# A change to a kernel

A Trainium2 kernel in raw Bass. Each change is traced through the code before it is run; then its result is given, and at the end why.

## The inputs

From the reference program:

~~~python
D_MODEL = 1024
BATCH = 1
SEQ = 512
DEPTH = 2
CHUNK = 64
Q_BLOCK = 128
A_WIDTH = D_MODEL // 2
A_HEADS = 4
A_DK = A_WIDTH // A_HEADS
A_DV = A_WIDTH // A_HEADS
B_WIDTH = D_MODEL - A_WIDTH
B_HEADS = 4
B_HEAD_DIM = B_WIDTH // (2 * B_HEADS)
EVEN_IN = 4 * A_WIDTH + 3 * B_WIDTH
C_HEADS = 16
C_HEAD_DIM = D_MODEL // C_HEADS
ODD_IN = 4 * D_MODEL + C_HEADS
D_FF = -(-8 * D_MODEL // (3 * 256)) * 256
N_EVEN = (DEPTH + 1) // 2
N_ODD = DEPTH // 2
ALPHA = (2 * DEPTH) ** 0.25
BETA = (8 * DEPTH) ** -0.25
MASK_VALUE = -1e30
kernel_name = "hybrid_hgrn2_diffattn_fox_deepnorm"
F32 = jnp.float32
_drawn_inputs = setup_inputs
def setup_inputs(seed: int = 0) -> dict:
    key = jax.random.key(seed)
    ks = jax.random.split(key, 21)
    nrm = lambda k, shape, s: jax.random.normal(k, shape, F32) * s
    d_in = D_MODEL ** -0.5
    return {
        "x": nrm(ks[0], (BATCH, SEQ, D_MODEL), 1.0),
        "even_w_in": nrm(ks[1], (N_EVEN, D_MODEL, EVEN_IN), d_in),
        "even_w_out": nrm(ks[2], (N_EVEN, D_MODEL, D_MODEL), d_in * BETA),
        "hgrn_lb_logits": nrm(ks[3], (N_EVEN, A_WIDTH), 0.1),
        "diff_lq1": nrm(ks[4], (N_EVEN, B_HEAD_DIM), 0.1),
        "diff_lk1": nrm(ks[5], (N_EVEN, B_HEAD_DIM), 0.1),
        "diff_lq2": nrm(ks[6], (N_EVEN, B_HEAD_DIM), 0.1),
        "diff_lk2": nrm(ks[7], (N_EVEN, B_HEAD_DIM), 0.1),
        "hgrn_norm_g": 1.0 + nrm(ks[8], (N_EVEN, A_DV), 0.02),
        "diff_norm_g": 1.0 + nrm(ks[9], (N_EVEN, 2 * B_HEAD_DIM), 0.02),
        "fox_w_in": nrm(ks[10], (N_ODD, D_MODEL, ODD_IN), d_in),
        "fox_w_out": nrm(ks[11], (N_ODD, D_MODEL, D_MODEL), d_in * BETA),
        "fox_b_f": 2.0 + nrm(ks[12], (N_ODD, C_HEADS), 0.1),
        "fox_qnorm_g": 1.0 + nrm(ks[13], (N_ODD, C_HEAD_DIM), 0.02),
        "fox_knorm_g": 1.0 + nrm(ks[14], (N_ODD, C_HEAD_DIM), 0.02),
        "ffn_w1": nrm(ks[15], (DEPTH, D_MODEL, 2 * D_FF), d_in),
        "ffn_w2": nrm(ks[16], (DEPTH, D_FF, D_MODEL), D_FF ** -0.5 * BETA),
        "ln1_g": 1.0 + nrm(ks[17], (DEPTH, D_MODEL), 0.02),
        "ln1_b": nrm(ks[18], (DEPTH, D_MODEL), 0.02),
        "ln2_g": 1.0 + nrm(ks[19], (DEPTH, D_MODEL), 0.02),
        "ln2_b": nrm(ks[20], (DEPTH, D_MODEL), 0.02),
    }
def setup_inputs(seed=0):
    import zlib
    import numpy as np
    out = dict(_drawn_inputs(seed))
    spreads = {}
    factors = {'diff_lq1': 3.054,
     'diff_lk1': 8.0,
     'diff_lq2': 8.0,
     'diff_lk2': 3.491,
     'hgrn_norm_g': 8.0,
     'diff_norm_g': 8.0,
     'fox_b_f': 64.0,
     'fox_qnorm_g': 8.0,
     'fox_knorm_g': 8.0}
    for name, (base, spread) in spreads.items():
        noise = np.random.default_rng([zlib.crc32(name.encode()), seed]).standard_normal(out[name].shape)
        drawn = base * np.exp(spread * noise) if base else spread * noise
        out[name] = __import__('jax').numpy.asarray(drawn.astype(out[name].dtype))
    for name, factor in factors.items():
        out[name] = (out[name] * factor).astype(out[name].dtype)
    return out
~~~

## The kernel

This version passes the check below. Parts that the changes do not touch are left out, as marked.

~~~python
import math
from contextlib import ExitStack
import concourse.bass as bass
from concourse import mybir
F32 = mybir.dt.float32
F32R = mybir.dt.float32r
BF16 = mybir.dt.bfloat16
U16 = mybir.dt.uint16
ALU = mybir.AluOpType
ACT = mybir.ActivationFunctionType
AX_X = mybir.AxisListType.X
P = 128
D = 1024
TS = 512
NT = TS // P
KD = D // P
DEPTH = 2
AH = 4
FH = 16
HD = 64
# ... lines 21 to 35 left out
PAIRS = FH // 2
# ... lines 37 to 39 left out
def weight_chunks(w):
# ... lines 41 to 46 left out
    def heads_major(stage, m, i, k0):
        rows = m[k0 * P:(k0 + KD // 2) * P, :].rearrange("(k p) n -> p k n", p=P)
# ... lines 49 to 97 left out
def build(nc, w, out):
# ... lines 99 to 102 left out
    with ExitStack() as ctx:
# ... lines 104 to 123 left out
        ident_bf = place("ident_bf", [P], BF16, 2)
        fox_mask = place("fox_mask", [P], BF16, 2)
        diff_mask = place("diff_mask", [P], BF16, 2)
        level_mask = place("level_mask", [len(LEVELS), P], BF16, 2)
        small = place("small", [48], F32, 4)
        eps_ln = place("eps_ln", [8], F32, 4)
        pick = place("pick", [FH], BF16, 2)
# ... lines 131 to 166 left out
        qk, e = take("qk", [2, 2, 2, TS], F32, 0)
# ... lines 168 to 173 left out
        p_fox, e = take("p_fox", [3, 2, TS], F32, e)
# ... lines 175 to 181 left out
        c_rows = at("c_rows", [P, TS], BF16, arena + 4 * e)
# ... lines 183 to 186 left out
        banks = ctx.enter_context(nc.psum_tensor("banks", [P, 8, 512], F32))
        psum = [banks[:, b, :] for b in range(8)]
        def sem(name):
            return ctx.enter_context(nc.semaphore(name))
# ... lines 191 to 200 left out
        act_step, dve_step = sem("act_step"), sem("dve_step")
        T_hi, T_lo = sem("T_hi"), sem("T_lo")
        S = {}
# ... lines 204 to 206 left out
        named("zeros", "norm_done", "o_ready", "up_lo", "fox_lo", "first_in", "first_hi", "first_lo", "oe_normed", "oe_z", "oe_hi", "oe_lo", "od_hi", "od_lo", "var_ready", "root_ready", "silu_done", "h_hi", "h_lo", "h_mul",
# ... lines 208 to 211 left out
              "fmax", "fexp", "fnorm", "fpT_a", "fpT_b", "c_split", "c_in", "o_gated", "o_hi", "o_lo")
        chunk_used = {}
        PAIR = {(t, t): t for t in range(NT)} | {(0, 1): 4, (2, 3): 5, (0, 2): 6, (0, 3): 7, (1, 2): 8, (1, 3): 9}
        uses, bank_count, last = {}, [0] * 8, [None] * 8
# ... lines 216 to 218 left out
        consts = [(masks_f32, w["c_masks"]),
# ... lines 220 to 225 left out
                  (gains[0:FH, 6:7], w["fox_b_f"].rearrange("o d -> d o")),
                  (gains[0:FH, 2:4], w["c_ones"][0:FH, :]),
# ... lines 228 to 230 left out
        lam_loads = [(lam_rows[:, i * HD:(i + 1) * HD], w[n][0:1, :].to_broadcast([P, HD]))
                     for i, n in enumerate(("diff_lq1", "diff_lk1", "diff_lq2", "diff_lk2"))]
# ... lines 233 to 253 left out
        for i, (c, p) in enumerate(mixed):
# ... lines 255 to 286 left out
                else:
                    out += [(c, p) for c in cs for p in range(PIECES)]
            return out
        F_UNITS = PAIRS * NT
        fox_steps = [(piece, None) for piece in pieces_of(FOX_LEAD)]
        for j, part in enumerate(FOX_PARTS):
            share = [[2, 1] * 4, [2, 1] * 4, [2] * 4 + [1] * 4, [2] * 6 + [0] * 2][j]
            between = pieces_of(part)
            for i, n in enumerate(share):
                mine, between = between[:n], between[n:]
# ... lines 297 to 303 stand in the diff
            c, p = fox_steps[i][0]
            stage = chunks[c][0]
            if stage[3] != "h" or c != stage_chunks[stage][1]:
                return None
            j = int(stage[4])
            return j, p, j * NT + p
        def values_at(i):
            if not 0 <= i < len(fox_steps) or fox_steps[i][0] is None:
                return None
            c, p = fox_steps[i][0]
            stage = chunks[c][0]
            return (stage, p) if stage[3] == "v" and stage_chunks[stage][-1] == c else None
        def gate_at(i):
            if not 0 <= i < len(fox_steps) or fox_steps[i][0] is None:
# ... lines 318 to 323 left out
        def first_step(stage, n=0):
            return [i for i, (piece, _) in enumerate(fox_steps) if piece and piece[0] == stage_chunks[stage][n]][0]
# ... lines 326 to 357 left out
        for at, (c, p) in enumerate(mixed):
# ... lines 359 to 388 left out
        def h_buf(j):
            return psum[4 + j % 2]
        @block.tensor
        def _(pe):
            mm = nc.tensor.matmul
            def open_bank(key, bank, reader):
                if last[bank]:
                    who, count = last[bank]
                    pe.wait_ge(freed[who][bank], count)
                read_count[reader][bank] += 1
                bank_count[bank] += 1
                last[bank] = (reader, read_count[reader][bank])
                uses[key] = (bank, bank_count[bank], reader)
                return psum[bank]
            def close_bank(key, ins):
                ins.then_inc(bank_full[uses[key][0]], 1)
            def used_with_bank(c, key):
                chunk_used[c] = (bank_full[uses[key][0]], uses[key][1])
# ... lines 407 to 416 left out
            def products(acc, l_hi, l_lo, r_hi, r_lo, first, final):
                mm(acc, l_hi, r_lo, start=first, stop=False)
                mm(acc, l_lo, r_hi, start=False, stop=False)
                return mm(acc, l_hi, r_hi, start=False, stop=final)
# ... lines 421 to 423 left out
            def feature_chunk(c, reader):
                stage, _, _ = chunks[c]
                weights_in(c)
                for j, key in enumerate(groups_of(c)):
                    acc = open_bank(key, next_gemm_bank(), reader)
# ... lines 429 to 434 left out
                    close_bank(key, ins)
# ... lines 436 to 438 left out
            def token_chunk(c, reader, src_hi, src_lo, k_base, first, final, width=512, places=None):
# ... lines 440 to 445 left out
                for t in range(NT):
                    key = (stage, t) if not isinstance(final, tuple) else (*final, t)
                    if first:
                        open_bank((stage, "acc", t, c), places[t] if places else next_gemm_bank(), reader)
                        acc_bank[t] = uses[(stage, "acc", t, c)]
                    acc = psum[acc_bank[t][0]][:, 0:width]
                    for k in range(nk):
# ... lines 453 to 455 left out
                        ins = products(acc, src_hi[:, k_base + k, tok], src_lo[:, k_base + k, tok],
                                       hi(c, k * width, width), lo(c, k * width, width),
                                       first and k == 0, bool(final) and k == nk - 1)
                    if final:
                        uses[key] = acc_bank[t]
                        close_bank(key, ins)
# ... lines 462 to 540 left out
            def even_out():
# ... lines 542 to 544 left out
                accs = (6, 7, 3, 0)
# ... lines 546 to 557 left out
                def first(t):
# ... lines 559 to 616 left out
            def fox_out():
# ... lines 618 to 620 left out
                def first(t):
# ... lines 622 to 758 left out
            def opening_chunk(c):
# ... lines 760 to 785 left out
                for j, key in enumerate(keys):
# ... lines 787 to 791 left out
                    close_bank(key, quarter(j, 1, 4))
# ... lines 793 to 796 left out
            def unit_products(u):
                kind, h, n = units[u]
                if kind in MM:
                    acc = open_bank(("unit", u), 4 + nth((*MM, "value"), u) % 4, "dve")
                    pe.wait_ge(S["decayed"], nth(MM, u) + 1)
                k, q = kT[:, h, :], qT[:, h, :]
                if kind == "diag":
                    for t in range(NT):
                        tok = slice(t * P, (t + 1) * P)
                        ins = mm(acc[:, tok], k[:, tok], q[:, tok], start=True, stop=True)
                if kind == "level":
                    z = 2 ** n
                    for t in range(NT):
                        tok = slice(t * P, (t + 1) * P)
                        ins = mm(halves(acc[:, tok], z)[:, :, 1, :], k[:, tok], halves(q[:, tok], z)[:, :, 1, :],
                                 start=True, stop=True)
                if kind == "near":
                    for i, t in enumerate((0, 2)):
                        ins = mm(acc[:, i * P:(i + 1) * P], k[:, t * P:(t + 1) * P], q[:, (t + 1) * P:(t + 2) * P],
                                 start=True, stop=True)
                if kind == "far":
                    for t in range(2):
                        ins = mm(acc[:, 2 * t * P:2 * (t + 1) * P], k[:, t * P:(t + 1) * P], q[:, 2 * P:4 * P],
                                 start=True, stop=True)
                if kind in MM:
                    close_bank(("unit", u), ins)
                if kind == "value":
                    acc = open_bank(("value", h), 4 + nth((*MM, "value"), u) % 4, "act")
                    pe.wait_ge(S["merge_done"], nth(MM, unit_of("far", h)) + 1)
                    pe.wait_ge(S["i_done"], NT)
                    for t in range(NT):
                        for s in range(t + 1):
                            ins = mm(acc[:, t * P:(t + 1) * P], scT[:, h % 2, PAIR[(s, t)], :],
                                     iv[:, s, h * P:(h + 1) * P], start=s == 0, stop=s == t)
                    close_bank(("value", h), ins)
# ... lines 832 to 849 left out
            def recurrent_out():
                c, places = chunk_at("out0"), (0, 1, 4, 5)
                weights_in(c)
                for t in range(NT):
                    key, tok = ("out0", "acc", t, c), slice(t * P, (t + 1) * P)
                    open_bank(key, places[t], "dve")
                    acc_bank[t] = uses[key]
                    for k0 in (0, 2):
                        pe.wait_ge(S["oe_hi"], k0 + 2)
                        pe.wait_ge(S["oe_lo"], k0 + 2)
                        for k in (k0, k0 + 1):
                            ins = products(psum[places[t]][:, :], o_hi_e[:, k, tok], o_lo_e[:, k, tok],
# ... lines 862 to 866 left out
            def turn_gated(h):
                pe.wait_ge(S["oe_normed"], NT)
                acc = open_bank(("oe", h), uses[("a_g", h)][0], "dve")
                for t in range(NT):
                    ins = nc.tensor.transpose(acc[:, t * P:(t + 1) * P], o_even[:, t, h * P:(h + 1) * P], ident[:, :])
                close_bank(("oe", h), ins)
            def diff_values(u):
# ... lines 874 to 877 left out
                bank = uses[("a_g", 2)][0] if u == SPARE_BANK_UNIT else 7 if u == N - 1 else 3
                acc = open_bank(("diff", u), bank, "dve")
                for j in range(i + 1):
                    ins = mm(acc[:, 0:P], pT_diff[:, u % 2, j * P:(j + 1) * P], bv[:, j, h * P:(h + 1) * P],
                             start=j == 0, stop=j == i)
                close_bank(("diff", u), ins)
            def map_scores(u):
                h, i = u // NT, u % NT
                n = (i + 1) * P
                maps = [open_bank(("score", u, m), 4 + 2 * (u % 2) + m, "act") for m in range(2)]
                for m, acc in enumerate(maps):
                    rows = slice(m * HD, (m + 1) * HD)
                    mm(acc[:, 0:n], bqT[rows, h, i * P:(i + 1) * P], bkT[rows, h, 0:n], start=True, stop=False)
            def map_masks(u):
                n = (u % NT + 1) * P
                for m in range(2):
                    b = 4 + 2 * (u % 2) + m
                    close_bank(("score", u, m), mm(psum[b][:, n - P:n], ident_bf[:, :], diff_mask[:, :],
                                                   start=False, stop=True))
            for s in range(N + 2):
# ... lines 898 to 909 left out
                if 2 <= s < N + 2:
# ... lines 911 to 913 left out
                    acc = open_bank(("pT", u), 2, "act")
# ... lines 915 to 917 left out
                    close_bank(("pT", u), ins)
# ... lines 919 to 927 left out
                if gate_of(s, 1) is not None and gate_of(s, 1) < AH - 1:
# ... lines 929 to 931 left out
            def turn_heads(j, t, n):
                pe.wait_ge(S["qn_done"], n + 1)
                key = ("heads", n)
                acc = open_bank(key, 3, "act")
                for i in range(4):
                    ins = nc.tensor.transpose(acc[:, i * P:(i + 1) * P], qn[:, n % 2, i * P:(i + 1) * P], ident[:, :])
                close_bank(key, ins)
            def pair_scores(s):
                pair, i = s // NT, s % NT
                j, n = s // PART_UNITS, (i + 1) * P
                if s == 0:
                    pe.wait_ge(S["c_in"], 16 * 6)
# ... lines 944 to 962 stand in the diff
                    acc = open_bank(("fT", u, m), 3 + m, ("act", "dve")[m])
                    for j in range(u % NT + 1):
                        ins = nc.tensor.transpose(acc[:, j * P:(j + 1) * P], p_fox[:, u % 3, m, j * P:(j + 1) * P],
                                                  ident[:, :])
                    close_bank(("fT", u, m), ins)
            def pair_values(u):
                pair, i = u // NT, u % NT
                pe.wait_ge(S["fpT_a"], u + 1)
                pe.wait_ge(S["fpT_b"], u + 1)
                bank = 5 if u == F_UNITS - 1 else 2
                if i == 0 or pair == PAIRS - 1:
                    open_bank(("fv", u), bank, "dve")
                else:
                    bank_count[2] += 1
                    uses[("fv", u)] = (2, bank_count[2], "dve")
                tok = slice(i * P, (i + 1) * P)
                for j in range(i + 1):
                    for m in range(2):
                        h = 2 * pair + m
                        ins = mm(psum[bank][m * HD:(m + 1) * HD, tok], v_all[:, j, h * HD:(h + 1) * HD],
                                 pT_fox[:, u % 2, m, j * P:(j + 1) * P], start=j == 0, stop=j == i)
                close_bank(("fv", u), ins)
            def values_of(s):
                if s >= F_UNITS - 1:
# ... lines 987 to 989 left out
            for i, (piece, s) in enumerate(fox_steps):
# ... lines 991 to 1001 left out
                    next(running[stage])
                if heads_at(i - TURN_LAG):
                    turn_heads(*heads_at(i - TURN_LAG))
                if s is None:
                    continue
                if F_UNITS - 2 <= s < F_UNITS + 2:
                    if s == F_UNITS - 2:
                        for gen in running.values():
                            drain(gen)
# ... lines 1011 to 1021 stand in the diff
                    for u in values_of(s):
                        pair_values(u)
            gemm_banks[0] = 4
            fox_out()
            swiglu(1)
        @block.sync
        def _(sp):
            def load(c, which=slice(None)):
                if c >= RAW:
                    sp.wait_ge(lo_ready, c - RAW + 1)
                for off, src, a, b, *pitch in chunks[c][1][which]:
# ... lines 1033 to 1036 left out
                    first = c == 0 and off == 0
                    sp.dma_start(dst, src).then_inc(S["first_in"] if first else w_loaded[c % RAW], 16)
# ... lines 1039 to 1052 left out
            def ffn_rows(l):
                sp.wait_ge(*chunk_used[stage_chunks[f"down{l}"][6]])
                for i, name in enumerate(("ln2_g", "ln2_b")):
                    sp.dma_start(rows_ffn[:, i, :], w[name][l:l + 1, :].to_broadcast([P, D])).then_inc(rows_in[l], 16)
            for c in range(2, len(chunks)):
                if c == stage_chunks["down0"][-1] + 1:
                    ffn_rows(0)
                for l in range(DEPTH):
                    if c == chunk_at(("out0", "up1")[l]):
# ... lines 1062 to 1064 left out
                        else:
                            sp.wait_ge(S["fexp"], F_UNITS)
                        for i, name in enumerate(("ln1_g", "ln1_b")):
                            sp.dma_start(norm_rows[2 * l][:, i, :], w[name][l:l + 1, :].to_broadcast([P, D])
                                         ).then_inc(rows_in[l], 16)
                if c == chunk_at("foxh1", 1) + 1:
                    sp.wait_ge(S["c_split"], 1)
                    for k in range(3):
                        sp.dma_start(c_rows[k * FH:(k + 1) * FH, :], c_parts[0:FH, k, :]).then_inc(S["c_in"], 16)
# ... lines 1074 to 1083 left out
        def _(pool):
            for c, (_, _, size) in enumerate(chunks):
# ... lines 1086 to 1108 left out
        def reader_of(eng, counts):
            def full(key):
                bank, n, _ = uses[key]
                eng.wait_ge(bank_full[bank], n)
                return psum[bank]
            def chain(ins, s):
                ins.then_inc(s, 1)
                counts[id(s)] = counts.get(id(s), 0) + 1
                eng.wait_ge(s, counts[id(s)])
            return full, chain
        @block.scalar
        def _(act):
            counts = {}
            full, chain = reader_of(act, counts)
            step = lambda ins: chain(ins, act_step)
            release = lambda ins, key: chain(ins, freed["act"][uses[key][0]])
            fn = nc.scalar.activation
# ... lines 1126 to 1128 left out
            for c, (_, loads, _) in enumerate(chunks):
                loaded[c % RAW] += 16 * (len(loads) if c else 1)
                need.append(loaded[c % RAW])
            def hi_upto(n):
                while rounded[0] < min(n, len(chunks)):
# ... lines 1134 to 1138 left out
                    chain(fn(w_hi[c % RING][:, 0:size], w_raw[c % RAW][:, 0:size], ACT.Copy), hi_ready)
                    rounded[0] += 1
            def split_hi(tag, t, rounds=(0, 1)):
                for r in rounds:
                    acc = full((tag, t, r))
                    dst = xT_hi[:, 4 * r:4 * r + 4, t * P:(t + 1) * P]
                    src = acc[:, :].rearrange("p (k n) -> p k n", k=4)
                    if tag == "o0":
                        chain(fn(dst, src, ACT.Copy, scale=gains[:, 1:2]), S["od_hi"])
                    else:
                        chain(fn(dst, src, ACT.Copy), T_hi)
            def root(dst, src, arg_sem, n, done, scale=1.0, bias=0.0):
                act.wait_ge(arg_sem, n)
                step(fn(dst, src, ACT.Ln, scale=scale, bias=bias))
                chain(fn(dst, dst, ACT.Exp, scale=-0.5), done)
            def evac(key, dst, src_fn, func=ACT.Copy, scale=1.0):
                acc = full(key)
                release(fn(dst, src_fn(acc), func, scale=scale), key)
# ... lines 1157 to 1159 left out
            chain(fn(w_hi[0][:, 0:half], w_raw[0][:, 0:half], ACT.Copy), S["first_hi"])
# ... lines 1161 to 1165 left out
            chain(fn(w_hi[0][:, half:SLOT], w_raw[0][:, half:SLOT], ACT.Copy), hi_ready)
# ... lines 1167 to 1171 left out
            chain(fn(small[:, 0:2], small[:, 0:2], ACT.Exp), S["lam_exp"])
            chain(fn(small[:, 16:20], small[:, 16:20], ACT.Exp), S["lam_exp"])
# ... lines 1174 to 1182 left out
            def unit_act(u):
                kind, h, n = units[u]
                if kind == "value":
                    acc = full(("value", h))
                    release(fn(o_even[:, :, h * P:(h + 1) * P], acc[:, :].rearrange("p (t n) -> p t n", t=NT),
                               ACT.Copy), ("value", h))
                    for t in range(NT):
                        chain(fn(junk[:, :], o_even[:, t, h * P:(h + 1) * P], ACT.Square,
# ... lines 1191 to 1223 left out
            for s in range(N + 4):
# ... lines 1225 to 1241 left out
                if s < N:
# ... lines 1243 to 1248 left out
                    if s >= 3:
                        bank, cnt, _ = uses[("pT", s - 3)]
                        act.wait_ge(bank_full[bank], cnt)
                    for m in range(2):
                        act.wait_ge(S["max_done"], s + 1)
                        key = ("score", s, m)
                        acc = full(key)
                        c = 24 + 4 * (s % 2) + m
                        ins = fn(p_map[:, s % 3, m, 0:n], acc[:, 0:n], ACT.Exp, bias=small[:, c:c + 1],
                                 accum_out=small[:, c + 2:c + 3])
                        release(ins, key)
# ... lines 1260 to 1263 left out
                if h is not None:
                    chain(fn(a_gate[:, h, :], full(("a_g", h))[:, :], ACT.Tanh, scale=0.5), S["gate_done"])
# ... lines 1266 to 1308 left out
            def ln_root(step_n, t):
                root(stats[:, t, 14:15], stats[:, t, 13:14], S["ln_arg"], step_n * NT + t + 1, S["ln_done"],
                     bias=eps_ln[:, 0:1])
# ... lines 1312 to 1326 left out
            def swiglu_act(l):
                for j, c in enumerate(stage_chunks[f"up{l}"]):
                    hi_upto(c + 2)
                    acc = full((f"up{l}", j, 0))
                    release(fn(silu_buf(j), acc[:, :], ACT.Silu), (f"up{l}", j, 0))
                    act.sem_inc(S["silu_done"], 1)
                    hi_upto(c + 3)
                    if j >= 1:
                        act.wait_ge(S["h_mul"], l * NF + j)
                        chain(fn(hT_hi[:, j - 1, :], h_buf(j - 1), ACT.Copy), S["h_hi"])
                act.wait_ge(S["h_mul"], l * NF + NF)
                chain(fn(hT_hi[:, NF - 1, :], h_buf(NF - 1), ACT.Copy), S["h_hi"])
# ... lines 1339 to 1343 left out
            def out_hi(f, tok=slice(0, TS), n=0):
                act.wait_ge(S["o_gated"], f + n + 1)
                dst = o_hi4[:, f, tok] if f < 4 else xT_hi[:, f, tok]
                chain(fn(dst, oT[:, f, tok], ACT.Copy, scale=0.5), S["o_hi"])
            def prob_copy(u):
                n = (u % NT + 1) * P
                acc = full(("fT", u, 0))
                if u >= 2:
                    full(("fv", u - 2))
                release(fn(pT_fox[:, u % 2, 0, 0:n], acc[:, 0:n], ACT.Copy), ("fT", u, 0))
                act.sem_inc(S["fpT_a"], 1)
            def turned_heads(j, t, n):
                acc = full(("heads", n))
                for part in range(2):
                    dst = qk[:, j % 2, part, :, t * P:(t + 1) * P]
                    src = acc[:, 256 * part:256 * (part + 1)].rearrange("p (k n) -> p k n", k=2)
                    ins = fn(dst, src, ACT.Copy, scale=gains[:, 4 + part:5 + part])
                    if part == 0:
                        step(ins)
                release(ins, ("heads", n))
                act.sem_inc(S["qk_done"], 1)
            for i, (piece, s) in enumerate(fox_steps):
# ... lines 1366 to 1372 left out
                if heads_at(i - 1):
# ... lines 1374 to 1377 left out
                    chain(fn(sq[:, :], q_raw[:, n % 2, :], ACT.Square), S["sq_done"])
# ... lines 1379 to 1386 left out
                if i == 2 * NT:
                    act.wait_ge(S["f_arg"], 1)
                    step(fn(gate_T[0:FH, 1, :], gate_T[0:FH, 1, :], ACT.Exp))
                if i == 2 * NT + 1:
                    nc.scalar.preload_act_table_set("natural_log")
                    chain(fn(gate_T[0:FH, 1, :], gate_T[0:FH, 1, :], ACT.Ln, bias=gains[0:FH, 2:3]), S["f_ln"])
                    nc.scalar.preload_act_table_set(LN_EXP)
                if i == 2 * NT + 3:
                    act.wait_ge(S["c_split"], 1)
                    for k in range(3):
                        nc.scalar.dma_start(c_rows[HD + k * FH:HD + (k + 1) * FH, :], c_parts[0:FH, k, :]
                                            ).then_inc(S["c_in"], 16)
                f = gate_at(i - 1)
                if f is not None:
                    if f >= 2:
                        act.wait_ge(S["o_gated"], f - 1)
                    evac((f"foxg{f // 2}", f % 2), gT[:, f % 2, :], whole, ACT.Tanh, 0.5)
                    act.sem_inc(S["g_done"], 1)
                    if f == 2:
                        out_hi(0)
                    if 2 <= f <= 4:
                        out_hi(f - 1)
# ... lines 1409 to 1429 stand in the diff
                if s == F_UNITS - 1:
                    out_hi(PAIRS - 2)
                if s == F_UNITS - 2:
                    hi_upto(stage_chunks["out1"][2] + 1)
                if s == F_UNITS + 2:
                    hi_upto(stage_chunks["out1"][3] + 1)
                if s is not None and s >= F_UNITS - 1:
                    t = s - (F_UNITS - 1)
                    out_hi(PAIRS - 1, slice(t * P, (t + 1) * P), t)
            nc.scalar.preload_act_table_set(LN_EXP)
# ... lines 1440 to 1445 left out
        def _(dve):
            counts = {}
            full, chain = reader_of(dve, counts)
            step = lambda ins: chain(ins, dve_step)
            release = lambda ins, key: chain(ins, freed["dve"][uses[key][0]])
# ... lines 1451 to 1453 left out
            def split_lo(tag, t, rounds=(0, 1)):
                for r in rounds:
                    split[0] += 1
                    acc = full((tag, t, r))
# ... lines 1458 to 1462 left out
                    release(tt(dst, src, high, ALU.subtract), (tag, t, r))
                    dve.sem_inc(T_lo, 1)
            def split_mixed(t):
                acc = full(("o0", t, 1))
# ... lines 1467 to 1470 left out
                release(ins, ("o0", t, 1))
# ... lines 1472 to 1486 left out
            step(v.tensor_copy(ident_bf[:, :], ident[:, :]))
            step(v.memset(eps_ln[:, 0:1], 1e-5))
            step(v.memset(eps_ln[:, 1:2], 1e-6))
            step(v.tensor_copy(fox_mask[:, :], masks_f32[:, 0, :]))
# ... lines 1491 to 1493 left out
            for m in range(2):
                dots = bv[:, 3, (4 + m) * HD:(5 + m) * HD]
                step(tt(dots, lam4[:, 2 * m, :], lam4[:, 2 * m + 1, :], ALU.mult))
                step(v.tensor_reduce(small[:, m:m + 1], dots, AX_X, ALU.add))
            lg = gains[:, 8:12]
            step(tt(small[:, 16:20], lg, lg, ALU.subtract))
# ... lines 1500 to 1502 left out
            for half in (slice(0, 3 * FH), slice(HD, HD + 3 * FH)):
                one = [ident_bf[half, half.start + k * FH:half.start + (k + 1) * FH] for k in range(3)]
                step(tt(pick[half, :], one[0], one[1], ALU.add))
                step(tt(pick[half, :], pick[half, :], one[2], ALU.add))
            dve.sem_inc(S["lam_arg"], 1)
            dve.wait_ge(S["lam_exp"], 2)
            step(tt(small[:, 2:3], small[:, 1:2], small[:, 0:1], ALU.subtract))
            step(ts(small[:, 2:3], small[:, 2:3], -LAM_INIT, None, ALU.add))
            step(v.reciprocal(small[:, 20:24], small[:, 16:20]))
            step(tt(small[:, 16:20], small[:, 16:20], small[:, 20:24], ALU.mult))
            step(tt(small[:, 8:12], small[:, 16:20], small[:, 16:20], ALU.subtract))
            step(ts(small[:, 12:16], small[:, 8:12], -1.0, 1.0, ALU.mult, ALU.add))
            dve.wait_ge(S["sig_done"], 1)
            for h in range(AH):
                step(ts(fT[:, h, :], kT[:, h, :], small[:, 12 + h:13 + h], small[:, 8 + h:9 + h], ALU.mult, ALU.add))
                step(ts(kT[:, h, :], fT[:, h, :], -1.0, 1.0, ALU.mult, ALU.add))
            def multiplied(kind, h, n=0):
                bank, cnt, _ = uses[("unit", unit_of(kind, h, n))]
                dve.wait_ge(bank_full[bank], cnt)
            def widen(h, z):
# ... lines 1523 to 1525 left out
                tt(q, q, seg[:, :, 0:1].to_broadcast([P, nb, z]), ALU.mult)
                tt(k, k, seg[:, :, 1:2].to_broadcast([P, nb, z]), ALU.mult)
# ... lines 1528 to 1550 left out
            def merge(u):
                kind, h, n = units[u]
                if kind in MM:
                    acc = full(("unit", u))
                    dst = scT[:, h % 2, 0:4, :]
                    src = acc[:, :].rearrange("p (t n) -> p t n", t=NT)
                    if kind == "diag":
                        if h >= 2:
                            bank, cnt, _ = uses[("value", h - 2)]
                            dve.wait_ge(bank_full[bank], cnt)
                        ins = tt(dst, src, ident[:, None, :].to_broadcast([P, NT, P]), ALU.mult)
                    elif kind == "level":
                        z = 2 ** n
                        m = LEVELS.index(z)
                        mask = level_mask[:, m:m + 1, :].bitcast(U16).to_broadcast([P, NT, P])
# ... lines 1566 to 1570 left out
                    release(ins, ("unit", u))
# ... lines 1572 to 1578 left out
            def norm_heads(t, part, done):
                o = o_even[:, t, 512 * part:512 * (part + 1)].rearrange("p (h d) -> p h d", h=AH)
                chain(tt(o, o, stats[:, t, 8:12].unsqueeze(2).to_broadcast([P, AH, P]), ALU.mult), done)
# ... lines 1582 to 1589 left out
            for s in range(N + 4):
                if s == N + 2:
                    split_mixed(0)
                if s < N:
# ... lines 1594 to 1596 left out
                    for m in range(2):
                        full(("score", s, m))
# ... lines 1599 to 1613 left out
                if 1 <= s <= N:
# ... lines 1615 to 1619 left out
                    step(v.reciprocal(inv, small[:, c:c + 2]))
                    step(stt(part, inv[:, 1:2], small[:, 2:3], small[:, c:c + 1], ALU.mult, ALU.mult))
# ... lines 1622 to 1628 left out
                if h is not None:
# ... lines 1630 to 1633 left out
                if h is not None:
                    y = a_gate[:, h, :]
                    release(stt(y, full(("oe", h))[:, :], gains[:, 0:1], y, ALU.mult, ALU.mult), ("oe", h))
# ... lines 1637 to 1640 left out
            def add_left(key, t, half):
                xs = x_res[:, t, half * 512:(half + 1) * 512]
                release(stt(xs, xs, ALPHA, full(key)[:, :], ALU.mult, ALU.add), key)
                step(v.bn_stats(stats[:, t, 6 * half:6 * half + 6], xs))
            def add_last(key, t):
                left = x_res[:, t, 512:1024]
                release(stt(left, left, ALPHA, full(key)[:, :], ALU.mult, ALU.add), key)
                for q in range(2):
                    xs = x_res[:, t, 512 + 256 * q:768 + 256 * q]
                    release(tt(xs, xs, full(("last", q))[:, 0:256], ALU.add), ("last", q))
                    step(v.bn_stats(small[:, 12 + 6 * q:18 + 6 * q], xs))
            def norm_tile(tag, name, n, t, within=None):
                st = stats[:, t, :]
                if tag == "n2_1" and t == NT - 1:
                    add_last((*name, 1, t), t)
                    chain(v.bn_aggr(st[:, 12:14], small[:, 0:24]), S["ln_arg"])
# ... lines 1657 to 1662 left out
                gain, bias = (norm_rows[n][:, i, :] for i in range(2))
# ... lines 1664 to 1670 left out
                if tag == "n2_1" and t == NT - 1:
                    for cols in (slice(0, D // 2), slice(D // 2, D)):
                        chain(stt(xs[:, cols], xs[:, cols], r, bias[:, cols], ALU.mult, ALU.add), S["norm_done"])
                    return
                chain(stt(xs, xs, r, bias, ALU.mult, ALU.add), S["norm_done"])
# ... lines 1676 to 1709 left out
            def swiglu_dve(l):
                for j in range(NF):
# ... lines 1712 to 1714 left out
                    acc = full((f"up{l}", j, 1))
                    release(tt(h_buf(j), silu_buf(j), acc[:, :], ALU.mult), (f"up{l}", j, 1))
# ... lines 1717 to 1722 left out
                if l == 1:
                    for q in range(2):
                        step(v.bn_stats(small[:, 6 * q:6 * q + 6], x_res[:, NT - 1, 256 * q:256 * (q + 1)]))
# ... lines 1726 to 1739 left out
            def square_sums(j, t, n):
                dve.wait_ge(S["sq_done"], n + 1)
                m = fox_ms[:, n % 2, :, :]
                chain(v.tensor_reduce(m[:, 0, :], sq[:, :].rearrange("p (h d) -> p h d", h=8), AX_X, ALU.add),
                      S["qsum"])
            def fox_heads(j, t, n):
# ... lines 1746 to 1751 left out
                if n >= 2:
                    full(("heads", n - 2))
                chain(tt(qn[:, n % 2, :].rearrange("p (h d) -> p h d", h=8),
                         q_raw[:, n % 2, :].rearrange("p (h d) -> p h d", h=8),
                         m[:, 1, :].unsqueeze(2).to_broadcast([P, 8, HD]), ALU.mult), S["qn_done"])
# ... lines 1757 to 1764 left out
            for i, (piece, s) in enumerate(fox_steps):
# ... lines 1766 to 1769 left out
                if i == 2 * NT:
                    z, e = gate_T[0:FH, 0, :], gate_T[0:FH, 1, :]
                    release(ts(z, full("fox_f")[0:FH, :], gains[0:FH, 6:7], None, ALU.add), "fox_f")
                    chain(stt(e, z, -1.0, z, ALU.mult, ALU.min), S["f_arg"])
                    step(ts(z, z, 0.0, None, ALU.min))
                if i == 2 * NT + 2:
                    dve.wait_ge(S["f_ln"], 1)
                    step(v.tensor_tensor_scan(z, z, e, 0.0, ALU.add, ALU.subtract))
                    parts = [c_parts[0:FH, k, :] for k in range(3)]
                    step(ts(parts[0], z, -1.0, None, ALU.mult))
                    step(stt(z, z, -1.0, parts[0], ALU.mult, ALU.subtract))
                    step(v.tensor_copy(parts[1], z))
# ... lines 1782 to 1801 stand in the diff
                    dve.wait_ge(S["fexp"], u + 1)
                    step(v.reciprocal(small[:, 32 + c:34 + c], small[:, 24 + c:26 + c]))
                    for m in range(2):
                        p = p_fox[:, u % 3, m, 0:n]
                        ins = ts(p, p, small[:, 32 + c + m:33 + c + m], None, ALU.mult)
                        chain(ins, S["fnorm"] if m else dve_step)
                if s is not None and 2 <= s < F_UNITS + 2:
                    u = s - 2
                    n = (u % NT + 1) * P
                    acc = full(("fT", u, 1))
                    if u >= 2:
                        full(("fv", u - 2))
                    release(v.tensor_copy(pT_fox[:, u % 2, 1, 0:n], acc[:, 0:n]), ("fT", u, 1))
                    dve.sem_inc(S["fpT_b"], 1)
                if s is not None and s >= 3:
                    u = s - 3
                    pair, t = u // NT, u % NT
                    if pair == PAIRS - 1 or t == NT - 1:
                        acc = full(("fv", u))
                    if pair == PAIRS - 1:
                        tok = slice(t * P, (t + 1) * P)
                        release(out_gate(pair, acc[:, tok], tok), ("fv", u))
# ... lines 1824 to 1828 left out
                        out_lo(pair, tok, t)
                    elif t == NT - 1 and pair == PAIRS - 2:
                        release(out_gate(pair, acc[:, :]), ("fv", u))
                        dve.sem_inc(S["o_gated"], 1)
                    elif t == NT - 1:
                        release(v.tensor_copy(oT[:, pair, :], acc[:, :]), ("fv", u))
                f = gate_at(i - 1)
                if f is not None and f <= 5:
# ... lines 1837 to 1839 left out
                if f is not None and 2 <= f <= 4:
# ... lines 1841 to 1846 left out
def _constants():
# ... lines 1848 to 1852 left out
    for n, z in enumerate(LEVELS):
# ... lines 1854 to 1857 left out
    for n, z in enumerate(LEVELS):
# ... lines 1859 to 1884 left out
~~~

## The check

Each version is built for the chip and then run in the instruction-level simulator with its race detector on. The run must end, and the outputs must be finite and agree with the reference within bounds. A version can fail by a data race, a semaphore race, a deadlock, NaN or inf, wrong values, a read of memory that it has not written, or a refusal by the build. The simulator fills memory that was never written with NaN and refuses most reads of bytes that still belong to an earlier tile.

## Change 1, to the kernel above

~~~diff
--- before.py
+++ after.py
@@ -297,7 +297,10 @@
                 fox_steps.append((mine[0] if mine else None, PART_UNITS * j + i))
                 fox_steps += [(piece, None) for piece in mine[1:]]
         fox_steps += [(None, F_UNITS + i) for i in range(3)]
-        SCORE_BANKS = [(5, 6), (5, 7), (6, 7)]
+        SCORE_BANKS = [(5, 6), (5, 6), (5, 7), (6, 7)]
+        def score_cols(s):
+            first = P if s % NT == 1 else 0
+            return first, first + (s % NT + 1) * P
         def heads_at(i):
             if not 0 <= i < len(fox_steps) or fox_steps[i][0] is None:
                 return None
@@ -944,19 +947,29 @@
                 if s % PART_UNITS == 0:
                     pe.wait_ge(S["qk_done"], NT * (j + 1))
                     pe.wait_ge(S["v_done"], NT * max(1, j))
-                accs = [open_bank(("fs", s, m), SCORE_BANKS[s % 3][m], "act") for m in range(2)]
+                beg, end = score_cols(s)
+                accs = [psum[b] for b in SCORE_BANKS[i]]
                 for m, acc in enumerate(accs):
                     rows = slice(m * HD, (m + 1) * HD)
-                    mm(acc[:, 0:n], qk[rows, j % 2, 0, pair % 2, i * P:(i + 1) * P], qk[rows, j % 2, 1, pair % 2, 0:n],
-                       start=True, stop=False)
+                    mm(acc[:, beg:end], qk[rows, j % 2, 0, pair % 2, i * P:(i + 1) * P],
+                       qk[rows, j % 2, 1, pair % 2, 0:n], start=i > 0, stop=False)
                 for m, acc in enumerate(accs):
                     h = 2 * pair + m
                     rows = slice(m * HD, m * HD + 3 * FH)
-                    mm(acc[:, 0:n], pick[rows, h:h + 1].to_broadcast([3 * FH, P]), c_rows[rows, 0:n],
-                       start=False, stop=False)
-                for m, acc in enumerate(accs):
-                    close_bank(("fs", s, m), mm(acc[:, n - P:n], ident_bf[:, :], fox_mask[:, :],
-                                                start=False, stop=True))
+                    mm(acc[:, beg:end], pick[rows, h:h + 1].to_broadcast([3 * FH, P]), c_rows[rows, 0:n],
+                       start=False, stop=i == 0)
+            def score_banks(s):
+                for m, b in enumerate(SCORE_BANKS[s % NT]):
+                    if s % NT == 1:
+                        uses[("fs", s, m)] = uses[("fs", s - 1, m)]
+                    else:
+                        open_bank(("fs", s, m), b, "act")
+            def pair_masks(s):
+                end, first = score_cols(s)[1], s % NT == 0
+                for m, b in enumerate(SCORE_BANKS[s % NT]):
+                    ins = mm(psum[b][:, end - P:end], ident_bf[:, :], fox_mask[:, :], start=first, stop=not first)
+                    if not first:
+                        close_bank(("fs", s, m), ins)
             def turn_pair(u):
                 pe.wait_ge(S["fnorm"], u + 1)
                 for m in range(2):
@@ -1011,11 +1024,21 @@
                         pe.wait_ge(S["o_hi"], 4)
                         pe.wait_ge(S["o_lo"], 4)
                     next(first_out[1])
+                if s < F_UNITS and s % NT == 0:
+                    score_banks(s)
+                    pair_masks(s)
+                    pair_scores(s)
+                    score_banks(s + 1)
+                    pair_scores(s + 1)
                 if s < F_UNITS - 1:
                     for u in values_of(s):
                         pair_values(u)
-                if s < F_UNITS:
+                if s < F_UNITS and s % NT == 0:
+                    pair_masks(s + 1)
+                if s < F_UNITS and s % NT > 1:
+                    score_banks(s)
                     pair_scores(s)
+                    pair_masks(s)
                 if 2 <= s < F_UNITS + 2:
                     turn_pair(s - 2)
                 if s >= F_UNITS - 1:
@@ -1409,21 +1432,23 @@
                     if f == PAIRS - 1:
                         out_hi(4)
                         out_hi(5)
-                if s is not None and 2 <= s < F_UNITS - 2:
+                if s is not None and 2 <= s < F_UNITS - 2 and s % NT != 0:
                     prob_copy(s - 2)
                 if s is not None and s < F_UNITS:
                     n = (s % NT + 1) * P
-                    act.wait_ge(S["fmax"], s + 1)
+                    act.wait_ge(S["fmax"], s + 2 if s % NT == 0 else s + 1)
                     if s >= 3:
                         full(("fT", s - 3, 1))
                     for m in range(2):
                         c = 2 * (s % 4) + m
                         key = ("fs", s, m)
-                        ins = fn(p_fox[:, s % 3, m, 0:n], full(key)[:, 0:n], ACT.Exp, bias=small[:, 16 + c:17 + c],
+                        beg, end = score_cols(s)
+                        ins = fn(p_fox[:, s % 3, m, 0:n], full(key)[:, beg:end], ACT.Exp, bias=small[:, 16 + c:17 + c],
                                  accum_out=small[:, 24 + c:25 + c])
-                        release(ins, key)
+                        if s % NT != 0:
+                            release(ins, key)
                     act.sem_inc(S["fexp"], 1)
-                if s is not None and F_UNITS - 2 <= s < F_UNITS + 2:
+                if s is not None and 2 <= s < F_UNITS + 2 and (s % NT == 0 or s >= F_UNITS - 2):
                     prob_copy(s - 2)
                 if heads_at(i - LOAD_LAG) == (3, NT - 1, 4 * NT - 1):
                     nc.scalar.preload_act_table_set("exp_and_others")
@@ -1782,20 +1807,26 @@
                     step(tt(z, z, parts[1], ALU.subtract))
                     chain(v.tensor_copy(parts[2], z), S["c_split"])
                 if s is not None and s < F_UNITS:
-                    n = (s % NT + 1) * P
-                    c = 2 * (s % 4)
-                    if s >= 4:
-                        dve.wait_ge(S["fexp"], s - 3)
+                    if s >= 4 and s % NT != 1:
+                        dve.wait_ge(S["fexp"], s - 2 if s % NT == 0 else s - 3)
                     for m in range(2):
                         full(("fs", s, m))
-                    a, b = SCORE_BANKS[s % 3]
-                    if b - a == 1:
-                        ins = v.tensor_reduce(small[:, 16 + c:18 + c], banks[:, a:b + 1, 0:n], AX_X, ALU.max,
-                                              negate=True)
-                    else:
-                        step(v.tensor_reduce(small[:, 16 + c:17 + c], psum[a][:, 0:n], AX_X, ALU.max, negate=True))
-                        ins = v.tensor_reduce(small[:, 17 + c:18 + c], psum[b][:, 0:n], AX_X, ALU.max, negate=True)
-                    chain(ins, S["fmax"])
+                    a, b = SCORE_BANKS[s % NT]
+                    if s % NT == 0:
+                        for u in (s, s + 1):
+                            beg, end = score_cols(u)
+                            c = 16 + 2 * (u % 4)
+                            chain(v.tensor_reduce(small[:, c:c + 2], banks[:, a:b + 1, beg:end], AX_X, ALU.max,
+                                                  negate=True), S["fmax"])
+                    if s % NT > 1:
+                        n, c = (s % NT + 1) * P, 16 + 2 * (s % 4)
+                        if b - a == 1:
+                            ins = v.tensor_reduce(small[:, c:c + 2], banks[:, a:b + 1, 0:n], AX_X, ALU.max,
+                                                  negate=True)
+                        else:
+                            step(v.tensor_reduce(small[:, c:c + 1], psum[a][:, 0:n], AX_X, ALU.max, negate=True))
+                            ins = v.tensor_reduce(small[:, c + 1:c + 2], psum[b][:, 0:n], AX_X, ALU.max, negate=True)
+                        chain(ins, S["fmax"])
                 if s is not None and 1 <= s <= F_UNITS:
                     u = s - 1
                     n, c = (u % NT + 1) * P, 2 * (u % 4)
~~~

### Trace

1. The hunks, in order.
   - `SCORE_BANKS` gains a fourth entry and is now indexed by `s % NT`. `score_cols` gives the columns: i=0 gives 0:128, i=1 gives 128:384, i=2 gives 0:384, i=3 gives 0:512.
   - `pair_scores` no longer opens banks. It writes columns beg:end with `start=i > 0` and `stop=i == 0` on the row term.
   - `score_banks` opens the banks, or aliases the keys of i=0 for i=1. `pair_masks` writes the mask, first for i=0 and last otherwise, and closes the bank only when i is not 0.
   - The PE loop issues units s and s+1 together at s % 4 == 0. The mask of s+1 comes after the values.
   - ScalarE: `prob_copy` moves after the exponentials when s % 4 == 0. The `fmax` wait becomes s+2 there, and `release` is skipped there.
   - VectorE: both maxima are taken at s % 4 == 0 and none at s % 4 == 1. The `fexp` wait becomes s-2 or s-3.

2. Columns and sizes. Units 0 and 1 share banks 5 and 6, and 384 fp32 columns are 1536 bytes of a 2048-byte bank. Unit 3 takes 512 columns, exactly one bank. For i=0, `psum[b][:, end - P:end]` is 0:128; for i=1 it is 256:384, the diagonal block of the 256 keys. Counted from each unit's first column, these agree with the old n-P:n.

3. Does the start of unit 1 damage unit 0? On bank 5 the order is: mask 0 with start=True on 0:128, scores 0 accumulating, row term 0 with stop, then scores 1 with start=True on 128:384. As the Trainium skill's PSUM page states, a first matmul clears the written bits of the whole bank and not the data. Unit 0 has no later matmul, so its sums stay. Unit 1's row term and mask then accumulate on 128:384, where bits are set. Adding the mask before the scores instead of after leaves a masked entry dominated by the mask, and an unmasked one starts from the mask's own entry.

4. New position of the mask operands. `pair_masks(0)` now precedes the `c_in`, `qk_done` and `v_done` waits, but it reads only `ident_bf` and `fox_mask`. Both are written by `step(v.tensor_copy(...))` early in the VectorE program, and PE already used `ident_bf` in `map_masks`. The scores themselves still stand behind the waits inside `pair_scores`.

5. Bank counts. `open_bank` for s=0 raises `bank_count[5]`, `bank_count[6]` and the act read counts once. `pair_masks(1)` closes each once, and ScalarE releases each once, at s=1, under the aliased keys. For s=2 PE opens 5 and 7 and waits for the release of bank 5, which unit 1's exponential gives. For s=4, banks 5 and 6 wait on units 2 and 3. The counts balance.

6. Can VectorE and ScalarE meet in a shared bank? VectorE waits for `bank_full` of `("fs", s, m)`, reached only after mask 1. It reduces 0:128 and 128:384 and raises `fmax` to 2. ScalarE at s=0 waits for `s + 2` = 2, so both reductions are complete. This pairing is ordered.

7. Slots of `small`. At s=4 VectorE rewrites 16:18 (last read by unit 0) and 18:20 (last read by unit 1). The wait is `fexp` >= 2, covering units 0 and 1 by count. At s=6 the wait is 3, covering unit 2. The counts are right provided an increment means that the exponential finished, which step 9 tests.

8. Deadlock? At s=4 PE waits for the exponentials of units 2 and 3 before `pair_values`. ScalarE at s=3 needs `fT` of unit 1, turned at PE step 3, and VectorE at s=3 needs only earlier work. ScalarE at s=4 needs mask 5, which follows values of earlier units; its `prob_copy(2)` needs `turn_pair(2)` at PE step 4, which needs `fnorm` 3 from VectorE step 3. No cycle appears. `values_of` is partly left out. The `prob_copy` conditions cover s=2..33 once each: s=28 by the second, 29 by the first, 30 to 33 by the second.

9. What completes the exponential when s % 4 == 0? Previously `release(ins, key)` was `chain(ins, freed["act"][...])`, that is `ins.then_inc(s, 1)` followed by `eng.wait_ge(s, ...)`. So ScalarE waited for each exponential before `act.sem_inc(S["fexp"], 1)`. Now the code reads:
   `if s % NT != 0:` / `release(ins, key)`
   and nothing takes the place of the chain otherwise. For s=0 the queue is: exp m=0, exp m=1, then `act.sem_inc(S["fexp"], 1)`, with no increment attached to either exponential and no wait.

10. Does the standalone increment imply completion? The PSUM page of the Trainium skill says that a sequencer instruction such as a nop or a semaphore operation waits only for earlier instructions to be dispatched, so an increment on it is not a completion signal. Other printed uses keep to that: `silu_done`, `qk_done` and `fpT_a` each follow a `release`. Here `fexp` can therefore reach 1 while both exponentials still run.

11. Who consumes that count? VectorE at s=1 skips the maxima, executes `dve.wait_ge(S["fexp"], u + 1)` with u=0, so 1, and then `v.reciprocal(small[:, 32 + c:34 + c], small[:, 24 + c:26 + c])`, reading 24:26. Those bytes are the `accum_out` of the two exponentials. It then multiplies `p_fox[:, 0, m, 0:128]` in place, bytes that those exponentials write.

12. Does another wait close it? VectorE's last wait before this is on `bank_full`, from PE, already satisfied before the exponentials began. Its own `fmax` precedes them. `prob_copy` is not issued at s=0. At s=4 `prob_copy(2)` follows the `sem_inc`, so its chain is too late. The release at s=1 comes after, and VectorE does not wait for it before the reciprocal of unit 0. Nothing orders the pair. It repeats at s=4, 8, ..., 28.

13. Other readers. The `fexp` wait at s=4 for rewriting 16:20 needs count 2; unit 1's exponentials are chained and follow unit 0's in ScalarE's FIFO, so that use is sound. PE's reopening of banks 5 and 6 hangs on the chained unit 1 likewise.

14. Weighing. The PSUM grouping, counts and waits hold. The lost completion wait is met at the first fox unit on every schedule, as unordered ScalarE writes and VectorE reads of `small[:, 24:26]` and `p_fox`. Stale sums or NaN could follow, but the unordered access comes first. The forecast is a data race; the remaining doubt is whether `sem_inc` is treated as ordered behind ScalarE's datapath work.

Verdict before the run: it fails with a data race (chance of passing: 8 in 100).

### Result

The version failed with a data race.

~~~text
RaceCondition: Single-core race (core 0)
READ(small_67) without proper synchronization with prior op WRITE(small_67) which is Activation instruction #452, but this READ is only synchronized with Activation instructions through #451.
Prior Instruction I-10243 : ACT Activation wait:S[bank5_full]>=37 out=[dt.float32@p_fox_99_set+2048:[[3072, 128], [1, 128]], dt.float32@small_67_set+24:[[48, 128], [1, 1]]] in=[dt.float32@banks_set+2560:[[4096, 128], [1, 128]], dt.float32@small_67_set+16:[[48, 128], [1, 1]], 1, 0] func=ActivationFunctionType.Exp 
Current Instruction I-12748 : DVE Reciprocal wait:S[fexp]>=21 out=[dt.float32@small_67_set+32:[[48, 128], [1, 2]]] in=[dt.float32@small_67_set+24:[[48, 128], [1, 2]]]  update:S[dve_step]++1
~~~

## Trying a fix

Step 9 found it. The message shows unit 20, whose count is `fexp` 21: Activation #452 is its m=0 exponential, reading bank 5 and writing column 24 of `small`; the DVE Reciprocal reads 24:26, covered only through #451. Both unchained exponentials need a completion wait before `sem_inc`.

~~~diff
--- before.py
+++ after.py
@@ -1448,4 +1448,6 @@
                         if s % NT != 0:
                             release(ins, key)
+                        else:
+                            step(ins)
                     act.sem_inc(S["fexp"], 1)
                 if s is not None and 2 <= s < F_UNITS + 2 and (s % NT == 0 or s >= F_UNITS - 2):
~~~

`step` makes ScalarE wait on `act_step` for each exponential before it raises `fexp`, so the Reciprocal and the in-place multiply of `p_fox` are ordered. The `freed` counts stay as they are, and banks 5 and 6 are still released by the second unit. The waits are on ScalarE's own work, so no cycle arises. What remains is an unseen fault after unit 20, likeliest in the last pair. Chance of passing: 89 in 100.

The patched version passed the check.

The run confirms that ordering the two exponentials before `sem_inc` is enough for the check, and that the `fexp` race hid no further fault there; the patched version was not run on a chip. The patch cures the fault and restores the earlier wait. It gives up queuing both exponentials and `sem_inc` back to back at s % 4 == 0. The bank sharing, the paired maxima and the later `prob_copy` stay. Whether one wait, on the second exponential alone, would do was not tested.

## Why change 1 failed

The deciding rule is in the Trainium skill's PSUM page: a semaphore operation on the sequencer waits for earlier instructions to be dispatched, not completed. In the original kernel `release(ins, key)` protected these lines. It freed the bank, and as a `chain` it also made ScalarE wait for each exponential before the bare `sem_inc`. By the same page a chip could be harmed too, since VectorE may read stale sums or scale `p_fox` early (not run).

The trace in hindsight. Step 9 decided it, with steps 10 and 11 giving the rule and the reader.

Step 14's "met at the first fox unit on every schedule" is not borne out by this run: the reported pair is unit 20, the sixth of the eight units with s % 4 == 0.

Step 12's "Nothing orders the pair" for unit 0 rested on left-out lines. Other VectorE waits, such as `sq_done` in `square_sums`, may sit before that reciprocal, and where it is called is not printed. The printed `share` lists allot units 0, 4, 8, 12 and 16 two pieces each, whose second piece becomes a step of its own before the next unit, while unit 20 is allotted one. That a wait belonging to such a second piece ordered the earlier units is likely but not shown. The same holds for step 12's "It repeats at s=4, 8, ..., 28": the run reported none of the units 4 to 16.

The result settles step 14's doubt: the checker does not treat `sem_inc` as ordered behind unfinished ScalarE work. The trace named no second, separate fault, and the patched version showed none.

To carry over. When a change drops or makes conditional an engine's wait on its own work, such as the one inside a bank release, check whether a later bare `sem_inc` relied on that wait as its proof of completion.
